# A change to a kernel

A Trainium2 kernel in raw Bass. Each change is traced through the code before it is run; then its result is given, and at the end why.

## The inputs

From the reference program:

~~~python
D_MODEL = 1024
BATCH = 1
SEQ = 256
DEPTH = 1
N_MEM = 256
SB_HEADS = 8
SB_HEAD_DIM = 64
SB_WIDTH = SB_HEADS * SB_HEAD_DIM
ML_HEADS = 4
ML_HEAD_DIM = 128
ML_WIDTH = ML_HEADS * ML_HEAD_DIM
ML_CONV = 4
ML_CHUNK = 128
XA_HEADS = 4
XA_HEAD_DIM = 128
XA_WIDTH = XA_HEADS * XA_HEAD_DIM
N_BRANCH = 3
D_FF = 2816
FF_CONV = 3
Q_BLOCK = 128
EPS = 1e-6
IN_SIZES = (SB_WIDTH, SB_WIDTH, SB_WIDTH, ML_WIDTH, ML_WIDTH, ML_WIDTH, ML_WIDTH,
            ML_HEADS, ML_HEADS, XA_WIDTH, N_BRANCH * D_MODEL)
IN_TOTAL = sum(IN_SIZES)
DEPTH_2 = 2
MEM_LEN = 256
HG_HEADS = 8
HG_KDIM = 128
HG_VDIM = 128
HG_QK_W = HG_HEADS * HG_KDIM
HG_WIDTH = HG_HEADS * HG_VDIM
HG_CHUNK = 64
MLA_HEADS = 8
MLA_NOPE = 64
MLA_ROPE = 32
MLA_VDIM = 64
MLA_WIDTH = MLA_HEADS * MLA_VDIM
MLA_Q_RANK = 256
MLA_KV_RANK = 128
ROPE_THETA = 10000.0
MEM_HEADS = 4
MEM_HDIM = 128
MEM_WIDTH = MEM_HEADS * MEM_HDIM
MIX_WIDTH = HG_WIDTH + MLA_WIDTH + MEM_WIDTH
IN_WIDTH = sum(IN_SIZES_2)
RMS_EPS = 1e-6
def setup_inputs(seed=0):
    out = dict(first_inputs(seed))
    for name, value in second_inputs(seed + 1).items():
        if name != "x":
            out[name + "_2"] = value
    return out
def setup_inputs(seed=0):
    import zlib
    import numpy as np
    out = dict(_drawn_inputs(seed))
    spreads = {}
    factors = {'g_mix': 3.499,
     'ml_conv_b': 8.0,
     'ml_b_i': 64.0,
     'ml_g_out': 8.0,
     'g_mem': 8.0,
     'xa_g_q': 8.0,
     'xa_g_k': 8.0,
     'g_ffn': 3.784,
     'ff_conv_b': 7.596,
     'mem_2': 6.149,
     'hgrn_lb_logits_2': 4.042,
     'hgrn_out_norm_2': 8.0,
     'mla_q_norm_2': 8.0,
     'mla_kv_norm_2': 8.0,
     'w_mla_uq_2': 4.52,
     'w_mla_uk_2': 5.019,
     'w_mla_uv_2': 2.892,
     'w_mem_k_2': 6.875,
     'w_mem_v_2': 5.94}
    for name, (base, spread) in spreads.items():
        noise = np.random.default_rng([zlib.crc32(name.encode()), seed]).standard_normal(out[name].shape)
        drawn = base * np.exp(spread * noise) if base else spread * noise
        out[name] = __import__('jax').numpy.asarray(drawn.astype(out[name].dtype))
    for name, factor in factors.items():
        out[name] = (out[name] * factor).astype(out[name].dtype)
    return out
~~~

## The kernel

This version passes the check below. Parts that the changes do not touch are left out, as marked.

~~~python
import contextlib
import math
import numpy as np
import concourse.bass as bass
from concourse import mybir
F32 = mybir.dt.float32
F32R = mybir.dt.float32r
U32 = mybir.dt.uint32
I32 = mybir.dt.int32
ALU = mybir.AluOpType
ACT = mybir.ActivationFunctionType
AX = mybir.AxisListType
P = 128
SEQ, DM = 256, 1024
NB = SEQ // P
# ... lines 16 to 23 left out
FT = D_FF // P
HG_H, HG_D = 8, 128
# ... lines 26 to 28 left out
TRI = P + P + P
HALVES = (64, 32, 16, 8, 4, 2, 1)
SMALL = HALVES[2:]
def constants():
# ... lines 33 to 56 left out
    at, n = {}, 0
    for name, a in parts.items():
        at[name] = (n, n + a.shape[1])
# ... lines 60 to 69 left out
    return np.ascontiguousarray(table), at, np.ascontiguousarray(tree.reshape(P, -1))
# ... lines 71 to 79 left out
def block1_groups(a):
    w = a["w_in"][0]
    o = {}
    at = 0
    for name, n in (("sbq", 512), ("sbk", 512), ("sbv", 512), ("mlq", 512), ("mlk", 512), ("mlv", 512),
                    ("mlo", 512), ("if", 8), ("xaq", 512), ("gate", 3 * DM)):
        o[name] = at
        at += n
# ... lines 88 to 105 left out
def layer_groups(a, L):
    w = a["w_in_2"][L]
    o = {}
    at = 0
    for name, n in (("hgq", DM), ("hgf", DM), ("hgi", DM), ("hgg", DM), ("ckv", Q_RANK + KV_RANK + ROPE),
                    ("mlag", 512), ("memq", 512), ("memg", 512)):
        o[name] = at
        at += n
# ... lines 114 to 123 left out
    at = [name for name, _ in groups].index("hgg0")
    groups[at:] = [("mlaout0", mlaout[0]), ("hgo0", []), ("hgg0", hg["hgg0"]), ("hgo1", []), ("hgg1", hg["hgg1"]), ("hgo2", []),
                   ("mlaout1", mlaout[1])]
# ... lines 127 to 134 left out
class Signals:
    def __init__(self, new):
# ... lines 137 to 229 left out
        self.mla_ptk = new("mla_ptk")
        self.mla_y = new("mla_y")
        self.mla_g = new("mla_g")
        self.mla_yh = new("mla_yh")
        self.mla_yl = new("mla_yl")
        self.hg_l = new("hg_l")
        self.hg_n = new("hg_n")
        self.hg_x = new("hg_x")
        self.hg_u = new("hg_u")
        self.hg_v = new("hg_v")
        self.hg_f = new("hg_f")
        self.hg_lt = new("hg_lt")
        self.hg_lh = new("hg_lh")
        self.hg_ll = new("hg_ll")
        self.hg_d = new("hg_d")
        self.hg_e = new("hg_e")
        self.hg_z = new("hg_z")
# ... lines 247 to 252 stand in the diff
        self.hg_sc = new("hg_sc")
        self.hg_yl = new("hg_yl")
        self.hg_sq = new("hg_sq")
        self.hg_ss = new("hg_ss")
        self.hg_r = new("hg_r")
        self.hg_y = new("hg_y")
        self.hg_yh = new("hg_yh")
        self.ln_v = new("ln_v")
        self.ln_r = new("ln_r")
        self.ln_s = new("ln_s")
        self.eps_ok = new("eps_ok")
        self.merged = new("merged")
STAGES1, STAGES2 = 8, 5
TURN1 = {"mem": (0, 0), "h": (4, 8), "ml": (8, 16), "mem2": (10, 20), "merged": (14, 28), "ffn": (18, 36), "end": (22, 44)}
TURN2 = {"x": (0, 0), "c": (4, 8), "mem2": (6, 11), "end": (10, 19)}
UNITS = 8
def stack_kernel(nc, a, out):
    groups = [((None, name), ps) for name, ps in block1_groups(a)]
    for L in range(LAYERS):
# ... lines 272 to 275 left out
    for key, ps in groups:
# ... lines 277 to 279 left out
        elif key[1] == "memq":
            runs = [((key[0], name), b, b + 2) for b in (0, 2) for name in ("memq", "memg")]
        elif key[1] == "hgi1":
            runs = [(key, 0, 3), ((key[0], "mlaout0"), 0, 2), (key, 3, 4)]
        elif key[1] in ("hgout1", "memg", "mlaout0"):
# ... lines 285 to 295 left out
    with ctx:
# ... lines 297 to 303 left out
        y_hi = sb("y_hi", [P, FT, SEQ], F32R)
        y_lo = sb("y_lo", [P, FT, SEQ], F32R)
# ... lines 306 to 316 left out
        stat = sb("stat", [P, 256])
# ... lines 318 to 322 left out
        mix = ctx.enter_context(nc.psum_tensor("mix", [P, 4, 512], F32))
# ... lines 324 to 330 left out
        def ar(at, *dims):
            v = arena[:, at:at + math.prod(dims)]
# ... lines 333 to 348 left out
            def link(ins):
                count[0] += 1
                ins.then_inc(sem, 1)
                eng.wait_ge(sem, count[0])
# ... lines 353 to 358 left out
        def bank(name, L=None):
            return proj[place[L, name] % 2][:, :, :]
        def tiles(name, L=None):
            return bank(name, L).rearrange("p b (j t) -> p (b j) t", t=SEQ)
        def stage(n, L):
            return s.mixed, n if L is None else STAGES1 + STAGES2 * L + n
# ... lines 365 to 398 left out
        AT, AC = ar(0, HG_H, TRI), ar(3072, 16, 32)
        HZ = [ar(4096 + n * 2048, 4, 2, SEQ) for n in range(2)]
        HQT, HKT, HV, HGT = ar(14336, 8, SEQ), ar(10240, 8, SEQ), ar(12288, NB, DM), ar(8192, 8, SEQ)
        LNG, LNB = ar(12288, DM), ar(13312, DM)
        LF_hi = y_hi[:, 0:8, :].rearrange("p k t -> p (k t)").rearrange("p (b d) -> p b d", b=NB)
        LF_lo = y_lo[:, 0:8, :].rearrange("p k t -> p (k t)").rearrange("p (b d) -> p b d", b=NB)
        C_hi, C_lo = y_hi[:, 8:11, :], y_lo[:, 8:11, :]
        MEM_hi, MEM_lo = y_hi[:, 14:22, :], y_lo[:, 14:22, :]
        STG8, STG44, STG10, STG16 = arena[0:8, 14336:15360], arena[0:44, 15360:15872], arena[0:10, 15872:16000], arena[0:16, 16000:16128]
        TREE_IN = ar(12288, 2048)
        def halves(mul, u, i):
            l = 4 * (u % 2) + i
            half = P if l == 0 else HALVES[l - 1]
            heads = slice(u // 2 * 2, u // 2 * 2 + 2)
            z = HZ[u % 2][:, i, :, :].rearrange("p h t -> p (h t)").rearrange("p (n s x) -> p n s x", s=2, x=half)
            k, q = HKT[:, heads, :], HQT[:, heads, :]
            kq = bass.AP(tensor=k.tensor, offset=k.offset, ap=[k.ap[0], [2 * half, SEQ // half], [q.offset - k.offset + half, 2], [1, half]])
            return mul(z, z, kq, ALU.mult)
        def pair_of(v, p):
            return v[:, 2 * p:2 * p + 2, :]
        def both(v, b_step, n):
            return bass.AP(tensor=v.tensor, offset=v.offset, ap=[v.ap[0], [TRI, 2], [b_step, 2], [1, n]])
        block = ctx.enter_context(nc.Block())
        @block.sync
        def _(sp):
# ... lines 424 to 437 left out
            for c in range(2):
                cols = slice(c * 512, (c + 1) * 512)
                sp.wait_ge(s.ln_x, 4 * LAYERS - 1 + c)
                sp.dma_start(out[0, P:SEQ, cols], X[:, 1, cols]).then_inc(s.out_done, 16)
            sp.wait_ge(s.out_done, 48)
        @block.gpsimd
        def _(pool):
            pool.wait_ge(s.x_in, 16)
            pool.dma_start(TREE_IN[:, :], a["tree"]).then_inc(s.tree_in, 16)
            pool.dma_start(rowbias[:, 0:4], a["ml_b_i"].to_broadcast([P, 4])).then_inc(s.rows_in, 16)
            pool.dma_start(rowbias[:, 4:8], a["ml_b_f"].to_broadcast([P, 4])).then_inc(s.rows_in, 16)
            pool.dma_start(gout[:, :], a["ml_g_out"].rearrange("l h d -> l (h d)").to_broadcast([P, 512])).then_inc(s.rows_in, 16)
            for b in range(NB):
                pool.dma_start(posi[:, b:b + 1], a["positions_2"][0, b * P:(b + 1) * P].rearrange("(p c) -> p c", c=1)).then_inc(s.rows_in, 16)
            mem2 = a["mem_2"][0].rearrange("(b p) d -> p b d", p=P)
            pool.wait_ge(s.ml_s, 1)
            pool.dma_start(MEM2_AT[None], mem2).then_inc(s.mem2_in, 16)
            for L in range(LAYERS):
                if L + 1 < LAYERS:
                    pool.wait_ge(*(stage(8, None) if L == 0 else stage(STAGES2, L - 1)))
# ... lines 458 to 464 stand in the diff
                pool.dma_start(LNB[:, :], a["ln_b_2"][L:L + 1, :].to_broadcast([P, DM])).then_inc(s.ln_in, 16)
# ... lines 466 to 472 stand in the diff
                    pe.wait_ge(evac[g % 2], g // 2)
                o_feature, o_token = tiles(name, L), bank(name, L)
                total = sum(piece_dims(loads)[0] for loads in ps)
                seen = sum(piece_dims(loads)[0] for loads in ps[:begin_at])
                k0 = tile0 + seen
                for n in range(begin_at, end_at):
                    loads = ps[n]
                    slot = at[n] % SPLIT
                    pe.wait_ge(s.w_lo, at[n] + 1)
                    k, cols = piece_dims(loads)
                    if ready is not None:
                        ready(seen + k)
                    wh = whi[slot][:, 0:k * cols].rearrange("p (k c) -> p k c", c=cols)
                    wl = wlo[slot][:, 0:k * cols].rearrange("p (k c) -> p k c", c=cols)
                    last = None
                    if name.rstrip("0123456789") in FEATURE_MAJOR:
                        rows = min(cols, P)
                        for j in range(cols // rows):
                            o = o_feature[0:rows, j, :]
                            for i in range(k):
                                begin, end = seen + i == 0, seen + i == total - 1
                                wc = slice(j * rows, (j + 1) * rows)
                                mm(o, wh[:, i, wc], hi[:, k0 + i, :], start=begin and j % 2 == 0, stop=False, skip_group_check=True)
                                mm(o, wh[:, i, wc], lo[:, k0 + i, :], start=False, stop=False, skip_group_check=True)
                                last = mm(o, wl[:, i, wc], hi[:, k0 + i, :], start=False, stop=end, skip_group_check=True)
                    else:
                        for b in range(NB):
                            o = o_token[:, b, 0:cols]
                            tb = slice(b * P, (b + 1) * P)
                            for i in range(k):
                                begin, end = seen + i == 0, seen + i == total - 1
                                mm(o, hi[:, k0 + i, tb], wh[:, i, :], start=begin, stop=False)
                                mm(o, hi[:, k0 + i, tb], wl[:, i, :], start=False, stop=False)
# ... lines 506 to 511 stand in the diff
            def project_by_block(name, L, hi, lo, begin_at, half):
                ps, at, o_token = shape[L, name], number[L, name], bank(name, L)
                for b in range(NB):
                    tb = slice(b * P, (b + 1) * P)
                    k0 = sum(piece_dims(loads)[0] for loads in ps[:begin_at])
                    for n in range(begin_at, len(ps)):
                        pe.wait_ge(s.w_lo, at[n] + 1)
                        k, cols = piece_dims(ps[n])
                        wh = whi[at[n] % SPLIT][:, 0:k * cols].rearrange("p (k c) -> p k c", c=cols)
                        wl = wlo[at[n] % SPLIT][:, 0:k * cols].rearrange("p (k c) -> p k c", c=cols)
                        o = o_token[:, b, 0:cols]
                        for i in range(k):
                            end = n == len(ps) - 1 and i == k - 1
                            mm(o, hi[:, k0 + i, tb], wh[:, i, :], start=False, stop=False)
                            mm(o, hi[:, k0 + i, tb], wl[:, i, :], start=False, stop=False)
                            last = mm(o, lo[:, k0 + i, tb], wh[:, i, :], start=False, stop=end)
                        if b == NB - 1:
                            last.then_inc(s.w_used, 1)
                        elif n == len(ps) - 1:
                            last.then_inc(half, 1)
                        k0 += k
            def turn(n, src, tile0=0):
                for k in range(tile0, tile0 + n):
                    for b in range(NB):
                        last = nc.tensor.transpose(mix[:, k // 2, (k % 2) * SEQ + b * P:(k % 2) * SEQ + (b + 1) * P], src(k, b), ident)
                    if k % 2 or k == tile0 + n - 1:
# ... lines 538 to 557 left out
            def values(V, W, heads):
                for hh, h in enumerate(heads):
# ... lines 560 to 571 left out
            project("xak", None, MEM_hi, MEM_lo, ready=lambda k: pe.wait_ge(s.mem_lo, k))
# ... lines 573 to 601 left out
            for grp, more in enumerate((("mlq", "mlk"), ("mlv", "mlo"))):
# ... lines 603 to 607 left out
                for hh in range(4):
                    h = 4 * grp + hh
                    rows = slice(64 * (h % 2), 64 * (h % 2) + 64)
# ... lines 611 to 653 left out
            project("out00", None, y_hi, y_lo, 4)
# ... lines 655 to 660 left out
            project("out01", None, y_hi, y_lo, 4)
# ... lines 662 to 677 left out
            for c in range(2):
                project(f"out2{c}", None, y_hi, y_lo, 0)
            for c in range(2):
                project(f"gate1{c}", None, act_hi, act_lo)
            for c in range(2):
                project(f"out1{c}", None, y_hi, y_lo, 8)
# ... lines 684 to 688 left out
            project("o0", None, act_hi, act_lo, ready=lambda k: pe.wait_ge(s.merged_lo, k))
# ... lines 690 to 694 left out
            project("up0", None, act_hi, act_lo, ready=lambda k: pe.wait_ge(s.ffn_lo, k))
            for c in range(1, FT // 2):
                project(f"up{c}", None, act_hi, act_lo)
            project("down0", None, y_hi, y_lo, ready=lambda k: pe.wait_ge(s.ff_l, (k + 1) // 2))
            project("down1", None, y_hi, y_lo, part=(0, 5))
            def layer(L):
# ... lines 701 to 703 left out
                if L == 0:
                    pe.wait_ge(*out_of("down0", None))
                    turn(KT // 2, lambda k, b: X[:, b, k * P:(k + 1) * P], 0)
                    project("down1", None, y_hi, y_lo, part=(5, 11), half=s.tok_half)
                    project("memq", L, act_hi, act_lo, ready=x_ready, part=(0, 2))
# ... lines 709 to 711 left out
                    project("memq", L, act_hi, act_lo, ready=x_ready, part=(2, 4))
                    project("memg", L, act_hi, act_lo, part=(2, 4))
                else:
# ... lines 715 to 717 left out
                    for part in ((0, 2), (2, 4)):
                        project("memq", L, act_hi, act_lo, ready=x_ready, part=part)
# ... lines 720 to 730 left out
                for c in range(2):
                    project(f"memout{c}", L, y_hi, y_lo)
# ... lines 733 to 785 left out
                def turn_logs(half):
                    for b in range(NB):
                        for j in range(4):
                            last = nc.tensor.transpose(mix[:, 2 + b, j * P:(j + 1) * P], HL[:, 4 * half + j, b * P:(b + 1) * P], ident)
# ... lines 790 to 792 left out
                def decays(u, begin, end):
                    pair, four = u // 2, u % 2
                    if u % 4 == 0 and begin == 0:
                        pe.wait_ge(s.hg_ll, 4 * L + (4 if u else 2))
                    for i in range(begin, end):
                        n, h, b = 4 * u + i, 2 * pair + i // 2, i % 2
                        if n >= 2:
                            pe.wait_ge(s.hg_e, 32 * L + n - 1)
                        o = mix[:, n % 2, :]
                        levels = tree[:, b, 4 * four:4 * four + 4, :].rearrange("p l t -> p (l t)")
                        mm(o, LF_hi[:, b, h * P:(h + 1) * P], levels, start=True, stop=False)
                        mm(o, LF_lo[:, b, h * P:(h + 1) * P], levels, start=False, stop=True).then_inc(s.hg_d, 1)
                pe.wait_ge(s.hg_f, L + 1)
                turn_logs(0)
                pe.wait_ge(s.mla_yl, L + 1)
                project("mlaout0", L, y_hi, y_lo, 8, part=(0, 1))
                pe.wait_ge(s.mla_g, 2 * L + 2)
                decays(0, 0, 2)
                turn_logs(1)
                pe.wait_ge(*stage(4, L))
# ... lines 813 to 848 stand in the diff
                    pe.wait_ge(s.hg_at, 4 * L + p + 1)
                    if p % 2 == 0:
                        pe.wait_ge(*out_of(f"hgi{p // 2}", L))
                    if p < 3:
                        g = place[L, f"hgo{p}"]
                        pe.wait_ge(evac[g % 2], g // 2)
                    for hd in range(2):
                        h = 2 * p + hd
                        o = pair_bank(p)[:, 0, hd * SEQ:(hd + 1) * SEQ]
                        mm(o, HV[:, 0, h * P:(h + 1) * P], AT[:, h, 0:SEQ], start=True, stop=False)
                        last = mm(o[:, P:SEQ], HV[:, 1, h * P:(h + 1) * P], AT[:, h, SEQ:TRI], start=False, stop=True)
                    last.then_inc(s.hg_o, 1)
                def squares(p):
                    pe.wait_ge(s.hg_sq, 4 * L + p + 1)
                    mm(pair_bank(p)[:, 1, :], ones, pair_of(HKT, p), start=True, stop=True).then_inc(s.hg_ss, 1)
                def y_ready(k):
# ... lines 865 to 870 stand in the diff
                        gates(4)
                    elif u < 7:
                        gates(u + 1)
                    else:
                        project("mlaout1", L, y_hi, y_lo, 8, part=(0, 1))
                    decays(u, 2, 4)
                    if u == 4:
# ... lines 878 to 893 stand in the diff
                squares(3)
                project("hgout0", L, y_hi, y_lo, ready=y_ready, part=(1, 3))
                project("hgout1", L, y_hi, y_lo, part=(0, 1))
                project("hgout0", L, y_hi, y_lo, ready=y_ready, part=(3, 4))
                if L + 1 < LAYERS:
                    project("hgout1", L, y_hi, y_lo, part=(1, 4), half=s.tok_half)
                else:
                    project_by_block("hgout1", L, y_hi, y_lo, 1, s.tok_half)
                if L + 1 < LAYERS:
                    project("memk", L, MEM_hi, MEM_lo)
            for L in range(LAYERS):
                layer(L)
        @block.scalar
        def _(act):
            fn = nc.scalar.activation
            split = [0]
            def split_until(n):
# ... lines 911 to 938 left out
            def turned(what, L, n, dst, scale, at=0):
                banks, _ = TURN1[what] if L is None else TURN2[what]
                if L is not None:
                    banks += TURN1["end"][0] + TURN2["end"][0] * L
                for k in range(at, at + n):
# ... lines 944 to 957 left out
            def attend_out(i, PB, y0, gated):
                for n in range(2):
# ... lines 960 to 965 left out
                    fn(y_hi[:, y0 + 2 * n:y0 + 2 * n + 2, :], src, ACT.Copy).then_inc(s.at_yh, 1)
# ... lines 967 to 1033 left out
            for grp in range(2):
# ... lines 1035 to 1053 left out
                fn(y_hi[:, 4 + 2 * grp:6 + 2 * grp, :], mix[:, 0, :].rearrange("p (j t) -> p j t", t=SEQ), ACT.Copy).then_inc(s.sb_yh, 1)
# ... lines 1055 to 1061 left out
            def gate(br, c, before=None):
                if before is not None:
# ... lines 1064 to 1079 left out
            turned("ml", None, 4, y_hi[:, 8:12, :], lambda k: 1.0)
# ... lines 1081 to 1104 left out
            def hidden_upper(c):
                act.wait_ge(s.ff_m, c + 1)
                fn(y_hi[:, 2 * c:2 * c + 2, :], FG[c % 2], ACT.Copy).then_inc(s.ff_h, 1)
# ... lines 1108 to 1124 left out
            def layer(L):
# ... lines 1126 to 1153 left out
                leave("hgq0", L, HQT[:, 0:4, :])
# ... lines 1155 to 1166 left out
                def below_one(half):
                    h = slice(4 * half, 4 * half + 4)
                    act.wait_ge(*out_of(f"hgf{half}", L))
                    link(fn(HT[:, h, :], HF[:, h, :], ACT.Abs))
                    return fn(HT[:, h, :], HT[:, h, :], ACT.Exp, scale=-1.0)
                def below_bound(half):
                    h = slice(4 * half, 4 * half + 4)
                    act.wait_ge(s.hg_u, 2 * L + half + 1)
                    return fn(HX[:, h, :], HX[:, h, :], ACT.Exp, scale=-1.0)
                def shares(grp):
                    act.wait_ge(s.mla_m, 2 * L + grp + 1)
                    for hh in range(4):
                        for b, cols in enumerate((slice(0, P), slice(P, TRI))):
# ... lines 1180 to 1185 left out
                def latent_out(grp):
                    act.wait_ge(s.mla_g, 2 * L + grp + 1)
                    fn(y_hi[:, 8 + 2 * grp:10 + 2 * grp, :], LY[grp], ACT.Copy).then_inc(s.mla_yh, 1)
# ... lines 1189 to 1206 left out
                leave("hgq1", L, HQT[:, 4:8, :])
# ... lines 1208 to 1214 left out
                def log_forget(half):
                    act.wait_ge(s.hg_lt, 2 * L + half + 1)
                    for b in range(NB):
                        fn(LF_hi[:, b, half * 512:half * 512 + 512], mix[:, 2 + b, :], ACT.Copy).then_inc(s.hg_lh, 1)
                def keys(b, e):
                    act.wait_ge(s.hg_n, L + 1)
                    for j in range(b, e):
                        fn(HKT[:, j, :], HKT[:, j, :], ACT.Exp, bias=cur[:, 12 + j:13 + j]).then_inc(s.hg_x, 1)
                def weights(u, b, e):
                    if u >= 2 and b == 0:
                        act.wait_ge(s.hg_pr, 8 * L + u - 1)
                    for i in range(b, e):
                        act.wait_ge(s.hg_d, 32 * L + 4 * u + i + 1)
                        fn(HZ[u % 2][:, :, i // 2, (i % 2) * P:(i % 2 + 1) * P], mix[:, i % 2, :].rearrange("p (l t) -> p l t", l=4), ACT.Exp).then_inc(s.hg_e, 1)
                def pair_bank(p):
                    return bank(f"hgo{p}", L) if p < 3 else mix[:, 0:2, :]
                def square(p):
                    act.wait_ge(s.hg_o, 4 * L + p + 1)
                    fn(pair_of(HKT, p), pair_bank(p)[:, 0, :].rearrange("p (h t) -> p h t", h=2), ACT.Square).then_inc(s.hg_sq, 1)
                def sums(p):
                    act.wait_ge(s.hg_ss, 4 * L + p + 1)
                    act.wait_ge(s.hg_w, 4 * L + p + 1)
                    fn(pair_of(HKT, p), pair_bank(p)[:, 1, :].rearrange("p (h t) -> p h t", h=2), ACT.Copy).then_inc(out_of(f"hgo{p}", L)[0], 1)
                def rounded(p):
                    act.wait_ge(s.hg_y, 4 * L + p + 1)
                    fn(pair_of(y_hi, p), pair_of(HQT, p), ACT.Copy).then_inc(s.hg_yh, 1)
# ... lines 1241 to 1253 left out
                for u in range(1, UNITS):
# ... lines 1255 to 1282 left out
                link(logs(HKT[:, 0:4, :], HKT[:, 0:4, :]))
                roots(HKT[:, 0:4, :]).then_inc(s.hg_r, 2)
                square(2)
                nc.scalar.preload_act_table(ACT.Ln)
                split_until(ahead_of("mlaout1", L, 0))
# ... lines 1288 to 1290 left out
                logs(pair_of(HKT, 2), pair_bank(2)[:, 1, :].rearrange("p (h t) -> p h t", h=2)).then_inc(out_of("hgo2", L)[0], 1)
# ... lines 1292 to 1294 left out
                roots(pair_of(HKT, 2)).then_inc(s.hg_r, 1)
                split_until(ahead_of("mlaout1", L, 1))
# ... lines 1297 to 1299 left out
                link(logs(pair_of(HKT, 3), pair_bank(3)[:, 1, :].rearrange("p (h t) -> p h t", h=2)))
                roots(pair_of(HKT, 3)).then_inc(s.hg_r, 1)
# ... lines 1302 to 1312 left out
        def _(dve):
            tt, ts, stt = nc.vector.tensor_tensor, nc.vector.tensor_scalar, nc.vector.scalar_tensor_tensor
            copy = nc.vector.tensor_copy
            split = [0]
            def split_until(n):
                while split[0] < n:
# ... lines 1319 to 1321 left out
                    tt(wlo[c % SPLIT][:, 0:w], raw[c % SLOTS][:, 0:w], f32(whi[c % SPLIT][:, 0:w]), ALU.subtract).then_inc(s.w_lo, 1)
# ... lines 1323 to 1328 left out
            def turned(what, L, n, hi, lo, scale, at=0, each=None):
                _, ntiles = TURN1[what] if L is None else TURN2[what]
                if L is not None:
                    ntiles += TURN1["end"][1] + TURN2["end"][1] * L
                for k in range(at, at + n):
                    if k % 2 == 0:
                        dve.wait_ge(s.tr_hi, ntiles + min(k + 2, at + n))
                    src = mix[:, k // 2, (k % 2) * SEQ:(k % 2 + 1) * SEQ]
                    if scale is None:
                        last = tt(lo[:, k, :], src, f32(hi[:, k, :]), ALU.subtract)
                    else:
                        last = stt(lo[:, k, :], src, scale(k), f32(hi[:, k, :]), ALU.mult, ALU.subtract)
                    if each is not None:
# ... lines 1342 to 1354 left out
            def attend_out(i, PB, y0, gate):
                for n in range(2):
                    hs = slice(2 * n, 2 * n + 2)
                    src = mix[:, n, :].rearrange("p (h t) -> p h t", h=2)
                    if gate is not None:
# ... lines 1360 to 1363 left out
                    y = slice(y0 + 2 * n, y0 + 2 * n + 2)
                    last = tt(y_lo[:, y, :], src, f32(y_hi[:, y, :]), ALU.subtract)
# ... lines 1366 to 1376 left out
            copy(cols1[:, 0:3, :].rearrange("p v k -> p (v k)"), mix[:, 0, 0:24]).then_inc(s.mixed, 1)
# ... lines 1378 to 1391 left out
            copy(cols1[:, 3:8, :].rearrange("p v k -> p (v k)"), mix[:, 0, 24:64])
            copy(cols2[:, :, :].rearrange("p v k -> p (v k)"), mix[:, 1, 0:176])
            copy(cols3[:, :], mix[:, 2, 0:10])
            copy(lb[:, 0:2, :].rearrange("p v k -> p (v k)"), mix[:, 2, 16:32]).then_inc(s.par_ok, 1)
# ... lines 1396 to 1398 left out
            tt(LBX[:, 0:8], lb[:, 0, :], lb[:, 1, :], ALU.subtract)
            tt(LBX[:, 8:16], lb[:, 1, :], lb[:, 0, :], ALU.subtract).then_inc(s.lb_a, 1)
            nc.vector.memset(cur[:, 4:12], NEG)
            nc.vector.memset(cur[:, 12:20], 0.0)
            copy(cur[:, 0:1], cols3[:, 2:3])
            copy(cur[:, 1:3], cols3[:, 4:6])
            copy(cur[:, 3:4], cols3[:, 8:9])
            dve.wait_ge(s.lb_b, 1)
            link(stt(LBX, LBX, 0.0, LBL, ALU.max, ALU.add))
# ... lines 1408 to 1410 left out
            link(copy(posf, posi[:, :]))
# ... lines 1412 to 1415 left out
            link(copy(turns[:, :], k))
            link(copy(k, turns[:, :]))
            for part in TURN_PARTS:
                link(stt(ang, k, -part, ang, ALU.mult, ALU.add))
# ... lines 1420 to 1440 left out
            def convolve(taps):
                for d in taps:
                    for j in range(8):
                        if d == 0:
                            last = ts(CV[:, j, :], PRE[:, j, :], cols1[:, 6, j:j + 1], cols1[:, 7, j:j + 1], ALU.mult, ALU.add)
                        else:
                            last = stt(CV[:, j, d:SEQ], PRE[:, j, 0:SEQ - d], cols1[:, 6 - d, j:j + 1], CV[:, j, d:SEQ], ALU.mult, ALU.add)
# ... lines 1448 to 1450 left out
            for grp, more in enumerate((("mlq", "mlk"), ("mlv", "mlo"))):
# ... lines 1452 to 1455 left out
                link(tt(SBB, SBB, SBA, ALU.subtract))
# ... lines 1457 to 1468 left out
                y = slice(4 + 2 * grp, 6 + 2 * grp)
                tt(y_lo[:, y, :], mix[:, 0, :].rearrange("p (j t) -> p j t", t=SEQ), f32(y_hi[:, y, :]), ALU.subtract)\
# ... lines 1471 to 1474 left out
            copy(ROWS[0][0:8, :], tiles("if")[0:8, 0, :]).then_inc(out_of("if", None)[0], 1)
# ... lines 1476 to 1483 left out
            link(stt(LF.rearrange("p (b h) -> p b h", b=NB), IF[:, :, 4:8], 0.0, l8, ALU.min, ALU.subtract))
# ... lines 1485 to 1488 left out
            tt(acol.rearrange("p (b h) -> p b h", b=NB), IF[:, :, 0:4], mix[:, 2, 0:8].rearrange("p (b h) -> p b h", b=NB), ALU.subtract)
# ... lines 1490 to 1492 left out
            for n in range(8):
                d = 1 << n
                copy(r4[dst][:, 0:d], r4[src][:, 0:d])
# ... lines 1496 to 1501 left out
            copy(emt, mix[:, 2, 16:24])
# ... lines 1503 to 1507 left out
            def branch(br, c):
                name, cols = f"out{br}{c}", slice(c * 512, (c + 1) * 512)
# ... lines 1510 to 1521 left out
            link(stt(MLW, mix[:, 0:4, 0:TRI], ML_D ** -0.5, MLD, ALU.mult, ALU.mult))
# ... lines 1523 to 1545 left out
            turned("ml", None, 4, y_hi[:, 8:12, :], y_lo[:, 8:12, :], None).then_inc(s.mixed, 1)
# ... lines 1547 to 1570 left out
            def hidden_lower(c):
                dve.wait_ge(s.ff_h, c + 1)
                y = slice(2 * c, 2 * c + 2)
                tt(y_lo[:, y, :], FG[c % 2], f32(y_hi[:, y, :]), ALU.subtract).then_inc(s.ff_l, 1)
            for c in range(FT // 2):
# ... lines 1576 to 1580 left out
                for d in (1, 2):
                    for j in range(4):
                        t = 2 * c + j % 2 + FT * (j // 2)
                        u = FU[c % 2][:, j, d:SEQ]
                        last = stt(u, tiles(name)[:, j, 0:SEQ - d], cols2[:, 2 - d, t:t + 1], u, ALU.mult, ALU.add)
# ... lines 1586 to 1593 left out
            def layer(L):
# ... lines 1595 to 1634 left out
                for b in range(NB):
# ... lines 1636 to 1642 left out
                    tt(t1, r[0], r[1], ALU.subtract)
# ... lines 1644 to 1652 left out
                    tt(k1, v[0], v[1], ALU.subtract)
                    link(tt(k2, v[2], v[3], ALU.add))
                    last = copy(LK[:, b, :, NOPE:QK_D], over(t, MLA_H))
# ... lines 1656 to 1658 left out
                def bound_gap(half):
                    dve.wait_ge(*out_of(f"hgf{half}", L))
                    h = slice(4 * half, 4 * half + 4)
                    for j in range(4 * half, 4 * half + 4):
                        last = ts(HX[:, j, :], HF[:, j, :], cur[:, 4 + j:5 + j], None, ALU.subtract)
                    link(last)
                    stt(HX[:, h, :], HX[:, h, :], -1.0, HX[:, h, :], ALU.mult, ALU.max).then_inc(s.hg_u, 1)
# ... lines 1666 to 1668 left out
                def maxima(grp):
                    dve.wait_ge(s.mla_s, 2 * L + grp + 1)
                    link(stt(LS, mix[:, 0:4, 0:TRI], QK_D ** -0.5, over(cst("hide"), 4), ALU.mult, ALU.add))
# ... lines 1672 to 1683 left out
                def latent_lower(grp, signal):
                    dve.wait_ge(s.mla_yh, 2 * L + grp + 1)
                    y = slice(8 + 2 * grp, 10 + 2 * grp)
                    tt(y_lo[:, y, :], LY[grp], f32(y_hi[:, y, :]), ALU.subtract).then_inc(signal, 1)
                def logs_lower(half):
                    for b in range(NB):
                        dve.wait_ge(s.hg_lh, 4 * L + 2 * half + b + 1)
                        cols = slice(half * 512, half * 512 + 512)
                        tt(LF_lo[:, b, cols], mix[:, 2 + b, :], f32(LF_hi[:, b, cols]), ALU.subtract).then_inc(s.hg_ll, 1)
# ... lines 1693 to 1696 left out
                link(stt(HT, HF, 0.0, HT, ALU.min, ALU.subtract))
# ... lines 1698 to 1703 left out
                for j in range(HG_H):
                    last = ts(HL[:, j, :], HF[:, j, :], cur[:, 4 + j:5 + j], 0.0, ALU.subtract, ALU.min)
# ... lines 1706 to 1708 left out
                dve.wait_ge(s.hg_v, L + 1)
                link(tt(HX, HX, HL, ALU.subtract))
                tt(HL, HT, HX, ALU.add).then_inc(s.hg_f, 1)
                split_until(ahead_of("hgi0", L, 2))
                latent_gated(1)
                split_until(ahead_of("hgi0", L, 3))
                logs_lower(0)
                latent_lower(1, s.mixed)
                split_until(ahead_of("hgi1", L, 0))
                dve.wait_ge(s.mla_pt, 2 * L + 2)
                tt(HKT, HT, HF, ALU.subtract).then_inc(s.hg_n, 1)
                logs_lower(1)
                dve.wait_ge(*done("mlaout0", L))
                tt(X[:, :, 0:512], bank("mlaout0", L), X[:, :, 0:512], ALU.add).then_inc(out_of("mlaout0", L)[0], 1)
                split_until(ahead_of("hgi1", L, 1))
                def factors(u):
                    dve.wait_ge(s.hg_e, 32 * L + 4 * u + 4)
# ... lines 1726 to 1733 stand in the diff
                        dve.wait_ge(s.hg_cp, 8 * L + u)
                    pair = u // 2
                    heads = slice(2 * pair, 2 * pair + 2)
                    ac = AC[:, 4 * pair:4 * pair + 4, :]
# ... lines 1738 to 1754 stand in the diff
                    dve.wait_ge(s.hg_cp, 8 * L + 2 * p + 2)
                    for j in range(4):
                        rows = slice(32 * j, 32 * j + 32)
                        last = copy(both(AT[rows, heads, 32 * j:32 * j + 32], SEQ, 32), AC[rows, 4 * p:4 * p + 4, :].rearrange("p (h b) t -> p h b t", b=2))
                    last.then_inc(s.hg_at, 1)
                def gated(p):
                    dve.wait_ge(s.hg_sq, 4 * L + p + 1)
                    o = bank(f"hgo{p}", L)[:, 0, :] if p < 3 else mix[:, 0, :]
                    tt(pair_of(HQT, p), o.rearrange("p (h t) -> p h t", h=2), pair_of(HGT, p), ALU.mult).then_inc(s.hg_w, 1)
                def scaled(p):
                    dve.wait_ge(s.hg_r, 4 * L + max(p + 1, 2))
                    dve.wait_ge(s.hg_w, 4 * L + p + 1)
                    stt(pair_of(HQT, p), pair_of(HQT, p), cur[:, 0:1], pair_of(HKT, p), ALU.mult, ALU.mult).then_inc(s.hg_y, 1)
                def lower(p):
                    dve.wait_ge(s.hg_yh, 4 * L + p + 1)
                    tt(pair_of(y_lo, p), pair_of(HQT, p), f32(pair_of(y_hi, p)), ALU.subtract).then_inc(s.hg_yl, 1)
                for u in range(UNITS):
                    if u == 5:
                        dve.wait_ge(*out_of("hgg0", L))
                        gated(0)
                    if u == 6:
                        gated(1)
                    factors(u)
# ... lines 1778 to 1784 stand in the diff
                    if u in (2, 4, 6):
                        diagonal(u // 2 - 1)
                    if u in (1, 2, 3):
                        split_until(ahead_of("hgg0", L, u - 1))
                    if u == 4:
                        split_until(ahead_of("hgg1", L, 0))
                    if u in (5, 6):
                        split_until(ahead_of("hgg1", L, u - 3))
                keep(UNITS - 1)
                dve.wait_ge(*out_of("hgg1", L))
                gated(2)
                scaled(0)
                diagonal(3)
                lower(0)
                split_until(ahead_of("mlaout1", L, 0))
                scaled(1)
                dve.wait_ge(*done("mlaout1", L))
                tt(X[:, :, 512:1024], bank("mlaout1", L), X[:, :, 512:1024], ALU.add).then_inc(out_of("mlaout1", L)[0], 1)
                lower(1)
                gated(3)
                scaled(2)
                split_until(ahead_of("mlaout1", L, 1))
                lower(2)
                split_until(ahead_of("hgout0", L, 0))
                scaled(3)
                lower(3)
                add_to_x("hgout0", L)
                def normed(b):
# ... lines 1813 to 1821 stand in the diff
                        stt(X[:, b, cols], X[:, b, cols], r, LNB[:, cols], ALU.mult, ALU.add).then_inc(s.ln_x, 1)
                st = stat[:, 128:152].rearrange("p (b c s) -> p b c s", b=NB, c=2)
                dve.wait_ge(*out_of("hgout0", L))
                for b in range(NB):
                    nc.vector.bn_stats(st[:, b, 0, :], X[:, b, 0:512])
                if L + 1 < LAYERS:
                    copy(cur[:, 0:1], cols3[:, 3:4])
                    copy(cur[:, 1:3], cols3[:, 6:8])
                    copy(cur[:, 3:4], cols3[:, 9:10])
                    copy(cur[:, 4:20], lb[:, 2:4, :].rearrange("p v k -> p (v k)"))
                split_until(pieces_until("hgout1", L))
                for b in range(NB):
                    if b:
                        dve.wait_ge(*done("hgout1", L))
                    else:
                        dve.wait_ge(s.tok_half, L + 2)
                    x = X[:, b, 512:1024]
# ... lines 1839 to 1874 left out
~~~

## The check

Each version is built for the chip and then run in the instruction-level simulator with its race detector on. The run must end, and the outputs must be finite and agree with the reference within bounds. A version can fail by a data race, a semaphore race, a deadlock, NaN or inf, wrong values, a read of memory that it has not written, or a refusal by the build. The simulator fills memory that was never written with NaN and refuses most reads of bytes that still belong to an earlier tile.

## Change 1, to the kernel above

~~~diff
--- before.py
+++ after.py
@@ -247,6 +247,7 @@
         self.hg_zero = new("hg_zero")
         self.hg_pr = new("hg_pr")
         self.hg_cp = new("hg_cp")
+        self.hg_outer = new("hg_outer")
         self.hg_at = new("hg_at")
         self.hg_o = new("hg_o")
         self.hg_w = new("hg_w")
@@ -458,7 +459,7 @@
                     pool.dma_start(MEM2_AT[L], mem2).then_inc(s.mem2_in, 16)
                 pool.wait_ge(s.hg_lt, 2 * L + 2)
                 pool.wait_ge(s.hg_n, L + 1)
-                pool.wait_ge(s.hg_z, 8 * L + 1)
+                pool.wait_ge(s.hg_z, 32 * L + 4)
                 nc.gpsimd.memset(arena[:, 0:3584], 0.0).then_inc(s.hg_zero, 1)
                 pool.wait_ge(s.hg_o, 4 * L + 4)
                 pool.dma_start(LNG[:, :], a["ln_g_2"][L:L + 1, :].to_broadcast([P, DM])).then_inc(s.ln_in, 16)
@@ -466,7 +467,7 @@
         @block.tensor
         def _(pe):
             mm = nc.tensor.matmul
-            def project(name, L, hi, lo, tile0=0, ready=None, part=None, half=None):
+            def project(name, L, hi, lo, tile0=0, ready=None, part=None, half=None, amid=None):
                 g, ps, at = place[L, name], shape[L, name], number[L, name]
                 begin_at, end_at = part or (0, len(ps))
                 if g >= 2 and begin_at == 0:
@@ -506,6 +507,8 @@
                                 last = mm(o, lo[:, k0 + i, tb], wh[:, i, :], start=False, stop=end)
                             if half is not None and n == len(ps) - 1 and b == 0:
                                 last.then_inc(half, 1)
+                            if amid is not None and b == 0:
+                                amid()
                     last.then_inc(s.w_used, 1)
                     k0 += k
                     seen += k
@@ -813,36 +816,46 @@
                 project("mlaout0", L, y_hi, y_lo, 8, part=(1, 2))
                 decays(0, 2, 4)
                 project("hgi1", L, act_hi, act_lo, part=(3, 4))
-                def products(u):
-                    pair, four = u // 2, u % 2
-                    pe.wait_ge(s.hg_z, 8 * L + u + 1)
+                def inner(u, levels):
                     low = 0 if u == UNITS - 1 else 2
-                    if 0 < u < UNITS - 1:
-                        pe.wait_ge(s.hg_cp, 8 * L + u)
-                    elif u == 0:
-                        pe.wait_ge(s.hg_ll, 4 * L + 4)
-                    Z = HZ[u % 2]
                     for hd in range(2):
-                        h = 2 * pair + hd
-                        if four == 0:
-                            z = Z[:, 0, hd, :]
-                            last = mm(mix[:, 2, hd * P:(hd + 1) * P], z[:, 0:P], z[:, P:SEQ], start=True, stop=True)
-                            for b in range(NB):
-                                z = Z[:, 1, hd, b * P:(b + 1) * P]
-                                at = SEQ + (2 * hd + b) * 64
-                                mm(mix[0:64, 2, at:at + 64], z[:, 0:64], z[:, 64:P], start=True, stop=True)
-                                z, at = Z[:, 2, hd, b * P:(b + 1) * P], (2 * hd + b) * 32
-                                for n in range(2):
-                                    mm(mix[64 * n:64 * n + 32, 3, at:at + 32], z[:, 64 * n:64 * n + 32], z[:, 64 * n + 32:64 * n + 64], start=True, stop=True)
-                        for l in ((3,) if four == 0 else (4, 5, 6, 7, 8)):
-                            zk, zq = (Z[:, l % 4, hd, :],) * 2 if l < 8 else (HKT[:, h, :], HQT[:, h, :])
-                            at_bank, at = (3, P) if l == 3 else (low, (l - 4) * P) if l < 8 else (low + 1, 0)
+                        h = 2 * (u // 2) + hd
+                        for l in levels:
+                            zk, zq = (HZ[u % 2][:, l % 4, hd, :],) * 2 if l < 8 else (HKT[:, h, :], HQT[:, h, :])
+                            at_bank, at = (3, (l // 8 + 1) * P) if l in (3, 8) else (low, (l - 4) * P)
                             at += hd * 64
                             for b in range(NB):
                                 for j in range(4):
                                     t = slice(b * P + 32 * j, b * P + 32 * j + 32)
                                     last = mm(mix[32 * j:32 * j + 32, at_bank, at + 32 * b:at + 32 * b + 32], zk[:, t], zq[:, t], start=True, stop=True)
-                    last.then_inc(s.hg_pr, 1)
+                    return last
+                def outer_products(u):
+                    pe.wait_ge(s.hg_z, 32 * L + 4 * u + 4)
+                    if u:
+                        pe.wait_ge(s.hg_cp, 8 * L + u)
+                    else:
+                        pe.wait_ge(s.hg_ll, 4 * L + 4)
+                    inner(u, (8,))
+                    Z = HZ[0]
+                    for hd in range(2):
+                        z = Z[:, 0, hd, :]
+                        mm(mix[:, 2, hd * P:(hd + 1) * P], z[:, 0:P], z[:, P:SEQ], start=True, stop=True)
+                        for b in range(NB):
+                            z = Z[:, 1, hd, b * P:(b + 1) * P]
+                            at = SEQ + (2 * hd + b) * 64
+                            mm(mix[0:64, 2, at:at + 64], z[:, 0:64], z[:, 64:P], start=True, stop=True)
+                            z, at = Z[:, 2, hd, b * P:(b + 1) * P], (2 * hd + b) * 32
+                            for n in range(2):
+                                mm(mix[64 * n:64 * n + 32, 3, at:at + 32], z[:, 64 * n:64 * n + 32], z[:, 64 * n + 32:64 * n + 64], start=True, stop=True)
+                    inner(u, (3,)).then_inc(s.hg_pr, 1)
+                def early_products(u):
+                    pe.wait_ge(s.hg_z, 32 * L + 4 * u + 2)
+                    pe.wait_ge(s.hg_outer, 4 * L + u // 2 + 1)
+                    inner(u, (4, 5))
+                def late_products(u):
+                    pe.wait_ge(s.hg_z, 32 * L + 4 * u + 4)
+                    pe.wait_ge(s.hg_cp, 8 * L + u)
+                    inner(u, (6, 7)).then_inc(s.hg_pr, 1)
                 def pair_bank(p):
                     return bank(f"hgo{p}", L) if p < 3 else mix[:, 0:2, :]
                 def outputs(p):
@@ -865,6 +878,8 @@
                     pe.wait_ge(s.hg_yl, 4 * L + k // 2)
                 for u in range(1, UNITS):
                     decays(u, 0, 2)
+                    if u % 2 == 0:
+                        early_products(u - 1)
                     if u < 4:
                         gates(u - 1)
                     elif u == 4:
@@ -878,16 +893,19 @@
                         squares(0)
                     if u in (3, 5):
                         outputs(u // 2 - 1)
-                    products(u - 1)
+                    if u % 2:
+                        outer_products(u - 1)
+                    else:
+                        late_products(u - 1)
                     if u == 3:
                         gates(3)
                     if u == 4:
                         gates(5)
                     if u == 6:
                         squares(1)
+                early_products(UNITS - 1)
                 outputs(2)
-                products(UNITS - 1)
-                project("mlaout1", L, y_hi, y_lo, 8, part=(1, 2))
+                project("mlaout1", L, y_hi, y_lo, 8, part=(1, 2), amid=lambda: late_products(UNITS - 1))
                 squares(2)
                 outputs(3)
                 project("hgout0", L, y_hi, y_lo, ready=y_ready, part=(0, 1))
@@ -1726,8 +1744,16 @@
                     if u % 2 == 0:
                         dve.wait_ge(s.hg_x, 8 * L + u + 2)
                     for i in range(4):
-                        last = halves(tt, u, i)
-                    last.then_inc(s.hg_z, 1)
+                        if u % 2 and i == 2:
+                            keep_widest(u - 1)
+                        halves(tt, u, i).then_inc(s.hg_z, 1)
+                def keep_widest(u):
+                    heads = slice(u, u + 2)
+                    dve.wait_ge(s.hg_pr, 8 * L + u + 1)
+                    if u == 0:
+                        dve.wait_ge(s.hg_zero, L + 1)
+                    copy(AT[:, heads, P:SEQ], mix[:, 2, 0:SEQ].rearrange("p (h t) -> p h t", h=2))
+                    copy(both(AT[0:64, heads, 64:P], SEQ, 64), mix[0:64, 2, SEQ:512].rearrange("p (h b t) -> p h b t", h=2, b=2)).then_inc(s.hg_outer, 1)
                 def keep(u):
                     dve.wait_ge(s.hg_pr, 8 * L + u + 1)
                     if u == UNITS - 1:
@@ -1738,17 +1764,17 @@
                     def masked(l, src):
                         return nc.vector.copy_predicated(ac, over(level[:, l - 3, :], 4), src.rearrange("p (n t) -> p n t", n=4))
                     if u % 2 == 0:
-                        copy(AT[:, heads, P:SEQ], mix[:, 2, 0:SEQ].rearrange("p (h t) -> p h t", h=2))
-                        copy(both(AT[0:64, heads, 64:P], SEQ, 64), mix[0:64, 2, SEQ:512].rearrange("p (h b t) -> p h b t", h=2, b=2))
                         for n in range(2):
                             rows = slice(64 * n, 64 * n + 32)
                             copy(both(AT[rows, heads, 64 * n + 32:64 * n + 64], SEQ, 32), mix[rows, 3, 0:P].rearrange("p (h b t) -> p h b t", h=2, b=2))
-                        last = masked(3, mix[:, 3, P:2 * P])
+                        link(masked(3, mix[:, 3, P:2 * P]))
+                        last = masked(8, mix[:, 3, 2 * P:3 * P])
                     else:
                         low = 0 if u == UNITS - 1 else 2
                         for l in range(4, 8):
-                            link(masked(l, mix[:, low, (l - 4) * P:(l - 3) * P]))
-                        last = masked(8, mix[:, low + 1, 0:P])
+                            last = masked(l, mix[:, low, (l - 4) * P:(l - 3) * P])
+                            if l < 7:
+                                link(last)
                     last.then_inc(s.hg_cp, 1)
                 def diagonal(p):
                     heads = slice(2 * p, 2 * p + 2)
@@ -1778,7 +1804,6 @@
                     if u == 0:
                         split_until(ahead_of("mlaout0", L, 0))
                     if u == 1:
-                        dve.wait_ge(s.hg_zero, L + 1)
                         split_until(ahead_of("hgi1", L, 3))
                     if u:
                         keep(u - 1)
@@ -1813,9 +1838,9 @@
                     r, x = stat[:, 76 + b:77 + b], X[:, b, :]
                     dve.wait_ge(s.ln_in, 32 * L + 32)
                     dve.wait_ge(s.ln_v, 2 * L + b + 1)
+                    stt(x, x, stat[:, 72 + 2 * b:73 + 2 * b], LNG, ALU.subtract, ALU.mult).then_inc(s.ln_s, 1)
                     dve.wait_ge(s.ln_r, 2 * L + b + 1)
                     nc.vector.reciprocal(r, r).then_inc(s.ln_s, 1)
-                    stt(x, x, stat[:, 72 + 2 * b:73 + 2 * b], LNG, ALU.subtract, ALU.mult).then_inc(s.ln_s, 1)
                     dve.wait_ge(s.ln_s, 4 * L + 2 * b + 2)
                     for c in range(2):
                         cols = slice(c * 512, (c + 1) * 512)
~~~

### Trace

1. Hunks in order.
   - `Signals` gains `hg_outer`.
   - Pool's wait on `hg_z` goes from `8 * L + 1` to `32 * L + 4`.
   - `project` gains `amid`, called after token block b == 0.
   - `products(u)` splits into `outer_products` (even u; levels 0 to 3 and 8; mix banks 2, 3), `early_products` (odd u; levels 4, 5) and `late_products` (odd u; levels 6, 7). Level 8 moves to bank 3, columns 256:384.
   - In the PE loop, the early half is placed after `decays(u, 0, 2)`. The final late half goes inside `mlaout1` piece 1.
   - `factors` increments `hg_z` four times per u, and odd u calls `keep_widest(u - 1)` before i == 2.
   - `keep` loses the two wide copies. Level 8 is masked in even u.
   - DVE's `hg_zero` wait moves from u == 1 into `keep_widest(0)`.
   - `normed` issues its first `stt` before the `ln_r` wait.

2. `hg_z` counts. Four per u and eight u give 32 per layer. `factors(0)` ends at 32L+4, which is the pool's value and that of `outer_products(0)`. `early_products(1)` waits 32L+6: halves(1,0) and halves(1,1), where l = 4*1+i gives levels 4 and 5 in `HZ[1][:, 0]` and `HZ[1][:, 1]`, the slices `l % 4` reads. `late_products(7)` waits 32L+32, the last one. DVE alone increments, in strict FIFO order. Any further wait on `hg_z` in left-out lines is not visible.

3. `hg_pr` counts. Outer and late each increment once, so eight per layer, in order 0, 1, …, 7. Does `weights(u)` overwrite `HZ[u % 2]` too soon? It waits `8 * L + u - 1`, so products of u-2 are complete. The early matmuls precede the late one, and the Trainium skill's TensorE page says MATMULs start and complete in program order, so the late increment covers them.

4. Bank 2. Outer(0) writes columns 0:512 after `hg_ll` 4L+4, which is DVE's last read of the logs there. `keep_widest(0)` reads them after `hg_pr` 8L+1. Early(1) writes 0:256 after `hg_outer` 4L+1, carried by the second copy, with the first ahead of it in DVE's queue. Late(1) writes 256:512 on the same PE queue, after that same wait. `keep(1)` reads after `hg_pr` 8L+2. Outer(2) waits `hg_cp` 8L+2, posted by `keep(1)`. A middle trip, u = 5, gives `hg_outer` 4L+3 from `keep_widest(4)`. No two engines meet in bank 2.

5. Bank 3. Level 2 uses 0:128, level 3 uses (0+1)*128 = 128:256, and level 8 uses (1+1)*128 = 256:384. The `masked` sources are `P:2 * P` and `2 * P:3 * P`, the same ranges. Every matmul here has start and stop set, so a cleared written-bit costs nothing. Outer(2) rewrites bank 3 after `hg_cp` 8L+2, which follows `keep(0)`'s reads. Early(1) may run during `keep(0)`, but in bank 2.

6. Banks 0 and 1 at the end. `early_products(7)` has low = 0. Could ACT still be reading decay data from bank 0? `halves(7, 0)` follows `hg_e` 32L+32, all ACT reads of this layer's decays, and early waits on that half's `hg_z`. `outputs(3)` later uses bank 0 only after `hg_at` 4L+4, from `diagonal(3)` behind `keep(7)`. This orders it.

7. Level 8 operands, now read one u earlier. Outer(0) reads HKT and HQT heads 0 and 1. `factors(0)` waited `hg_x` 8L+2, so keys j = 0, 1 are exponentiated; for u = 6 it waited 8L+8. The halves read HQT as well, before `hg_z`. The overwriters are `square(p)`, after `hg_o`, and `gated(p)`, after `hg_sq`, both later.

8. AC and AT. In even `keep`, masked(3) is linked before masked(8), so the same AC bytes are ordered. Odd `keep(1)` writes those AC bytes after `hg_pr` 8L+2, and late(1) waited `hg_cp` 8L+1, so masked(8) has landed. The last, `keep(7)`, also has its own `hg_cp` wait. In odd `keep`, 4, 5 and 6 are linked and 7 carries `hg_cp`. Does applying 8 first alter values? Levels 3 to 7 use halves 16 to 1 and 8 is the undivided product; the masks' construction is left out, and disjoint masks, one per highest differing bit, are what the structure implies. AT: the wide copies cover columns 128:256 on all rows, plus 64:128 and 320:384 on rows 0:64; the 32-wide copies cover rows 0:32 at 32:64 and rows 64:96 at 96:128, with the same at +256. These do not overlap.

9. The zeroing. `keep_widest(0)` is now the first writer of AT in a layer and waits `hg_zero` L+1; `keep(0)` follows it in the queue. Pool's memset needs only `hg_lt`, `hg_n` and `factors(0)`, none of which lies behind `keep_widest(0)`.

10. Does `keep_widest(0)` block weights PE needs? It now stands before `split_until(ahead_of("hgi1", L, 3))`, while outer(0) on PE follows hgi1 piece 3 and `gates(0)`. With hgi1 piece 0 as number N, the runs give mlaout0 N+3 and N+4, hgi1 piece 3 N+5, then hgg0 from N+6. `ahead_of` is left out, but DVE waits `done("mlaout0", L)` with only `ahead_of("hgi1", L, 0)` split, so in the passing kernel that reaches at least N+5 as a count: five ahead. Then `ahead_of("hgi1", L, 1)` gives at least N+6, covering piece 3, and `ahead_of("mlaout0", L, 0)` at u == 0 gives at least N+8, covering hgg0's first pieces. No cycle, taking that look-ahead as constant.

11. `mlaout1` piece 1 now precedes late(7), while DVE sits in `keep(7)` on `hg_pr` 8L+8. Its split must come earlier: at u == 6 `ahead_of("hgg1", L, 3)`. hgo2 has no pieces, so mlaout1 pieces are two at most past hgg1 piece 3, inside the five. ACT's high half must also be ready; its loop is partly left out, but the printed waits after it, `square(2)` on `hg_o` 4L+3, depend on `outputs(2)`, which precedes the project.

12. Other loops. Early(u) in PE trip u+1 needs DVE past `keep_widest(u - 1)`, which needs outer(u-1) in PE trip u, already issued. For u = 5, `gated(0)` needs hgg0 and `outputs(0)`, both from PE trip 3. For u = 7, DVE's trip 6 needs `outputs(1)`, PE trip 5. Late(7) needs `hg_cp` 8L+7 from `keep(6)`, after outer(6). No wait closes on itself.

13. `amid`: DVE adds `bank("mlaout1")` to X in token layout, so the token branch runs. One piece and b == 0 give one call. It writes mix bank 0, while the project writes a proj bank, and `last` is then set again by b == 1, so `w_used` is right.

14. `normed`: the `stt` reads the mean, x and LNG, ordered by `ln_v` and `ln_in`. The reciprocal touches `stat[:, 76 + b]` only. The final stage waits for both `ln_s` increments. The product (x − mean)·g does not use r.

15. Weighing. No fault stands. The riskiest new access is early_products' write into bank 2 beside DVE's reads, closed by `pe.wait_ge(s.hg_outer, 4 * L + u // 2 + 1)`. What remains is the left-out look-ahead (deadlock) and the left-out mask table. The forecast is a pass.

Verdict before the run: it passes the check (chance of passing: 87 in 100).

### Result

The version passed the check. It also gave the right result on a Trainium2 chip.

## Why change 1 passed

A near version failed with a data race:

~~~text
PsumBankConflict: PSUM bank conflict (core 0): PE WRITE(mix) and the earlier DVE READ(mix) both use PSUM bank 6, partitions 0-31, and nothing orders them: the earlier instruction is DVE instruction #657 and engine PE is only synchronized with DVE instructions through #652.
Prior Instruction I-11304 : DVE TensorCopy wait:S[hg_pr]>=1 out=[dt.float32@arena_set+64:[[16384, 64], [384, 2], [256, 2], [1, 64]]] in=[dt.float32@mix_set+1280:[[2048, 64], [1, 256]]] 
[cut]
~~~

From that version to this one:

~~~diff
--- before.py
+++ after.py
@@ -1753,5 +1753,6 @@
                     if u == 0:
                         dve.wait_ge(s.hg_zero, L + 1)
-                    copy(AT[:, heads, P:SEQ], mix[:, 2, 0:SEQ].rearrange("p (h t) -> p h t", h=2)).then_inc(s.hg_outer, 1)
+                    copy(AT[:, heads, P:SEQ], mix[:, 2, 0:SEQ].rearrange("p (h t) -> p h t", h=2))
+                    copy(both(AT[0:64, heads, 64:P], SEQ, 64), mix[0:64, 2, SEQ:512].rearrange("p (h b t) -> p h b t", h=2, b=2)).then_inc(s.hg_outer, 1)
                 def keep(u):
                     dve.wait_ge(s.hg_pr, 8 * L + u + 1)
@@ -1764,5 +1765,4 @@
                         return nc.vector.copy_predicated(ac, over(level[:, l - 3, :], 4), src.rearrange("p (n t) -> p n t", n=4))
                     if u % 2 == 0:
-                        copy(both(AT[0:64, heads, 64:P], SEQ, 64), mix[0:64, 2, SEQ:512].rearrange("p (h b t) -> p h b t", h=2, b=2))
                         for n in range(2):
                             rows = slice(64 * n, 64 * n + 32)
~~~

The easiest break is bank 2. `early_products(1)` writes `mix` bank 2, columns 0:256, which DVE has to evacuate first. `pe.wait_ge(s.hg_outer, 4 * L + u // 2 + 1)` keeps it right, because `hg_outer` is incremented by the second of the two wide copies in `keep_widest`. Both reads of bank 2 are then finished, the first being ahead in DVE's FIFO queue.

In the near version the first copy carried `hg_outer`, and the copy of `mix[0:64, 2, SEQ:512]` stayed in `keep`. The message names that copy: source `mix_set+1280` is 2*512 + 256, 64 partitions by 256 columns, waiting `S[hg_pr]>=1`. PE was synchronized only through #652, likely the first copy, and the read is #657. The PE write is not named; likely it is a matmul of `early_products(1)`.

The columns, 0:256 against 256:512, are disjoint. The deciding rule is the Trainium skill's PSUM page: two engines collide on one bank × quadrant, whichever bytes they touch. The message agrees: bank 6, partitions 0-31, nothing orders them.

Bank 3 needs no such signal: early products never write it, and the next `outer_products` in the layer waits for `hg_cp`.

The trace in hindsight. The forecast was right. Step 4 decided it: "carried by the second copy, with the first ahead of it in DVE's queue".

Step 9 is false twice. "the first writer of AT in a layer": Pool's `memset(arena[:, 0:3584], 0.0)` covers AT (8 × 384 = 3072 columns) and precedes it through `hg_zero`. "Pool's memset needs only `hg_lt`, `hg_n` and `factors(0)`": Pool's queue also holds, when `L + 1 < LAYERS`, `pool.wait_ge(*(stage(8, None) if L == 0 else stage(STAGES2, L - 1)))` before it.

Two more statements are inexact, without harm. Step 4's "`hg_ll` 4L+4, which is DVE's last read of the logs there": in `logs_lower` that count is posted by the read of `mix` bank 3; bank 2's last log read posts 4L+3, just ahead of it in DVE's queue. Step 11's "`mlaout1` piece 1 now precedes late(7)" holds for its weight wait and token block 0 only; block 1 follows `amid()`.

Steps 10 and 11 guessed the left-out `ahead_of`; step 8 inferred the masks; step 13 inferred the token branch. The pass settles deadlock for this build, and that values stay within bounds.

To carry over. When a semaphore is added so that TensorE may refill a PSUM bank early, list every remaining read of that bank by another engine and check that TensorE's waits cover all of them, even where the columns are disjoint.
